# A change to a kernel

A Trainium2 kernel in Tile. Each change is traced through the code before it is run; then its result is given, and at the end why.

## The inputs

From the reference program:

~~~python
D_MODEL = 1024
BATCH = 1
SEQ = 512
DEPTH = 2
DEC_BATCH = 1
DEC_SEQ = 1024
PAST_LEN = 128
N_MIXERS = 2
N_A_LAYERS = (DEPTH + 1) // 2
N_B_LAYERS = DEPTH // 2
A_HEADS = 8
A_Q_LORA = 384
A_KV_LORA = 256
A_NOPE = 128
A_ROPE = 64
A_V = 128
A_WIDTH = A_HEADS * A_V
A_IN = A_Q_LORA + A_KV_LORA + A_ROPE + A_WIDTH
ROPE_THETA = 10000.0
Q_BLOCK = 128
B_WIDTH = 2 * D_MODEL
B_GROUPS = 8
B_GROUP_DIM = B_WIDTH // B_GROUPS
B_CHUNK = 128
B_IN = 3 * B_WIDTH
RMS_EPS = 1e-6
LN_EPS = 1e-5
kernel_name = "hybrid_mla_gmlp_encoder"
_first_inputs = setup_inputs
_narrow_inputs = setup_inputs
~~~

The reference program's inputs, by name, type and shape:

~~~text
x_prompt: float32 [1, 512, 1024]
x_sample: float32 [1, 1024, 1024]
norm_g: float32 [2, 1024]
final_g: float32 [1024]
a_w_in: float32 [1, 1024, 1728]
a_q_norm: float32 [1, 384]
a_kv_norm: float32 [1, 256]
a_w_q_up: float32 [1, 384, 1536]
a_w_kv_up: float32 [1, 256, 2048]
a_w_out: float32 [1, 1024, 1024]
b_w_in: float32 [1, 1024, 6144]
b_ln_g: float32 [1, 2048]
b_ln_b: float32 [1, 2048]
b_w_s: float32 [1, 8, 128, 128]
b_b_s: float32 [1, 8, 128]
b_w_out: float32 [1, 2048, 1024]
~~~

## The kernel

This version passes the check below. Parts that the changes do not touch are left out, as marked.

~~~python
from contextlib import ExitStack
import numpy as np
import concourse.bass as bass
import concourse.tile as tile
from concourse import mybir
from concourse.masks import make_identity
F32 = mybir.dt.float32
F32R = mybir.dt.float32r
AF = mybir.ActivationFunctionType
ALU = mybir.AluOpType
AX = mybir.AxisListType
D = 1024
KD = D // 128
TP, TS = 512, 1024
# ... lines 15 to 18 left out
C = 512
V_NG0, V_NG1, V_FG, V_QG, V_KVG, V_LG, V_LB = 0, 8, 16, 24, 27, 29, 45
N_VEC = 61
H = 384
# ... lines 23 to 25 left out
class Weights:
# ... lines 27 to 29 left out
        self.raw, self.made, self.parts = {}, {}, {}
        self.n_dma = self.n_split = 0
        self.ahead, self.dma_ahead = ahead, dma_ahead
    def _load(self, i):
        src = self.srcs[self.order[i]]
# ... lines 35 to 41 left out
        self.raw[i] = t, n
    def _split(self, i):
        made = self.made.pop(i, None)
        raw, n = made(*self.raw.pop(i, ())) if made else self.raw.pop(i)
# ... lines 46 to 69 left out
def trunk_kernel(tc, A):
# ... lines 71 to 74 left out
    def open_pool(name, side="left", **kw):
        es_p = ExitStack()
        p = es_p.enter_context(tc.tile_pool(
            name=name, bufs=1, side=side, reuse_waits="tile", **kw))
        opened[name] = es_p
        return p
    def close_pool(name):
        opened.pop(name).close()
# ... lines 83 to 90 left out
    for G in range(2):
# ... lines 92 to 100 left out
    def step(fn, *keys):
        prog.append((keys, fn))
    st = {}
    def mm_tile(name="mm"):
        return st["ps"].tile([128, C], F32, tag=st["mm"], bufs=4, name=name)
    def big_tile(name="big"):
        return st["ps"].tile([128, 2 * C], F32, tag="big", bufs=2, name=name)
    def tmp(name="tmp", dtype=F32):
        return st["tp"].tile([128, C], dtype, tag="tmp", bufs=5, name=name)
# ... lines 110 to 115 left out
    def split(hi, lo, src):
        act.copy(hi, src)
        dve.tensor_tensor(out=lo, in0=src, in1=hi.bitcast(F32), op=ALU.subtract)
# ... lines 119 to 134 left out
    def ones_mm(parts):
        ps = mm_tile("ps_n")
        pe.matmul(ps, st["onesr"], parts[0], start=True, stop=False)
        pe.matmul(ps, st["onesr"], parts[1], start=False, stop=True)
        return ps
    def norm_r(parts, n_feat, eps=RMS_EPS):
        ps = ones_mm(parts)
# ... lines 142 to 152 left out
        ps = mm_tile("ps_st")
# ... lines 154 to 159 left out
        ps = mm_tile("ps_bc")
# ... lines 161 to 164 left out
    def sq_acc(acc, src, first, on_dve=False):
# ... lines 166 to 177 left out
    def vec(i):
        return st["vec"][:, i:i + 1]
    def new_acc():
        return st["ap"].tile([128, C], F32, tag="acc", bufs=st["acc_n"], name="acc")
    def setup():
# ... lines 183 to 193 left out
        st["one"] = const.tile([128, 2], F32, name="one")
# ... lines 195 to 198 left out
        st["vec"] = const.tile([128, N_VEC], F32, name="vec")
# ... lines 200 to 202 left out
        for g in range(3):
            for k in range(KD):
                st["x1d", g, k] = st["dram"].tile([128, C], F32, name=f"x1_{g}_{k}")
# ... lines 206 to 210 left out
    class AIn:
# ... lines 212 to 231 left out
        def stats0(self, c):
            st["n0", self.b, c] = split_tmp(st.pop(("acc", self.b, c)))
# ... lines 234 to 239 left out
        def stats2(self, c):
            if self.b == "s":
                bc = bcast_rstd(st.pop(("r0", self.b, c)))
            else:
                bc = ones_mm(st.pop(("n1", self.b, c)))
# ... lines 245 to 252 left out
        def evac(self, f, c):
            b, n_ch = self.b, self.n_ch
            ps = st.pop(("aps", b, f, c))
            rbc = st["rbc", b, c]
            cc = slice(c * C, (c + 1) * C)
            if f < 5:
                if c == 0:
                    st["raw", b, f] = st["gp", b].tile(
                        [128, n_ch * C], F32, tag="g", bufs=8, name="raw")
                raw = st["raw", b, f][:, cc]
                dve.tensor_tensor(out=raw, in0=ps, in1=rbc, op=ALU.mult)
                first = f in (0, 3)
# ... lines 265 to 267 left out
            elif f == 5:
# ... lines 269 to 280 left out
                if c == 0:
                    for nm in ("krh", "krl"):
                        st[nm, b] = st["krp", b].tile([128, n_ch * C], F32R, name=nm)
# ... lines 284 to 299 left out
        def lat2(self, kv, c):
            b = self.b
            bc = (bcast_rstd if b == "s" else ones_mm)(st.pop(("l1", b, kv, c)))
            cc = slice(c * C, (c + 1) * C)
            for f in (3, 4) if kv else (0, 1, 2):
                raw = st["raw", b, f][:, cc]
# ... lines 306 to 312 left out
    def a_in_s():
        a = AIn("s", 2)
        def begin():
# ... lines 316 to 319 left out
            W = st["W"]
# ... lines 321 to 325 left out
        def mm_part(f, c, ks):
            wh, wl = st["w0"][f]
            ps = st["aps", "s", f, c]
            for k in ks:
                hh, hl = st["h", "s", k, c]
# ... lines 331 to 333 left out
        def k_step(k, c):
            def fn():
                if c == 0:
                    raw = st["W"].pool.tile([128, 384], F32, tag="w_raw", bufs=3, name="w0raw")
                    nc.sync.dma_start(out=raw, in_=A["wa0"][k])
                a.load_split(k, c, sq_on_dve=(c == 0))
                if c == 0:
                    for f in range(3):
                        split(st["w0"][f][0][:, ksl(k)], st["w0"][f][1][:, ksl(k)], raw[:, ksl(f)])
                if c == 1 and k == 0:
                    t = [big_tile(), big_tile()]
                    for f in range(3):
                        st["aps", "s", f, 1] = t[f // 2][:, (f % 2) * C:(f % 2 + 1) * C]
                if c == 0 or k < 4:
                    for f in range(3):
                        mm_part(f, c, [k])
                elif k == 7:
                    for f in range(3):
                        mm_part(f, c, range(4, 8))
# ... lines 353 to 383 left out
    def a_in_p(first):
# ... lines 385 to 388 left out
        prep = [begin] + [lambda k=k: a.load_split(k, 0) for k in range(KD)]
# ... lines 390 to 412 left out
    def attention(b, n_ch):
        T = n_ch * C
        nb = 8 if n_ch == 2 else 2
        nv = 2 * n_ch
        def begin():
            ap = st["at", b] = open_pool("att" + b)
            for nm in ("cos", "sin"):
                st[nm] = ap.tile([128, T], F32, name=nm)
                nc.sync.dma_start(out=st[nm], in_=A[nm][:, :T])
        def p_k(h, c):
            def fn():
                wh, wl = st["W"].get(("wh", h))
                ps = mm_tile()
                cc = slice(c * C, (c + 1) * C)
                mm3(ps, [(wh[:, ksl(3 + k)], wl[:, ksl(3 + k)],
                          st["lat", b, 3 + k][0][:, cc], st["lat", b, 3 + k][1][:, cc])
                         for k in range(2)])
                if c == 0:
                    st["k", h] = [st["at", b].tile([128, T], F32R, tag="k" + x, bufs=2, name="k" + x)
                                  for x in "hl"]
                split(st["k", h][0][:, cc], st["k", h][1][:, cc], ps)
            return fn, ("wh", h)
        def p_q(h, c):
            def fn():
                wh, wl = st["W"].get(("wh", h))
                ps = mm_tile()
                cc = slice(c * C, (c + 1) * C)
                mm3(ps, [(wh[:, ksl(k)], wl[:, ksl(k)],
                          st["lat", b, k][0][:, cc], st["lat", b, k][1][:, cc])
                         for k in range(3)])
                st["q", h, c] = [st["at", b].tile([128, C], F32R, tag="q" + x, bufs=2, name="q" + x)
                                 for x in "hl"]
                split(st["q", h, c][0], st["q", h, c][1], ps)
            return fn, ("wh", h)
        def p_qr(p, c):
            cc = slice(c * C, (c + 1) * C)
            def f1():
# ... lines 450 to 454 left out
                qx, qs = st["qx"], st["qs"] = tmp("qx"), tmp("qs")
                act.copy(qx, ps)
# ... lines 457 to 459 left out
            def f2():
                qx, qs = st["qx"], st["qs"]
                dve.tensor_tensor(out=qx, in0=qx, in1=st["cos"][:, cc], op=ALU.mult)
                dve.tensor_tensor(out=qs, in0=qs, in1=st["sin"][:, cc], op=ALU.mult)
            def f3():
                qr = st["qx"]
                dve.tensor_tensor(out=qr, in0=qr, in1=st["qs"], op=ALU.add)
                for e in range(2):
                    t = st["at", b].tile([128, C], F32R, tag="qr", bufs=2 + n_ch, name="qr")
                    s, o = 64 * e, 64 * (1 - e)
                    act.copy(t[s:s + 64], qr[s:s + 64])
                    dve.tensor_tensor(out=t[o:o + 64], in0=qr[s:s + 64],
                                      in1=t[s:s + 64].bitcast(F32), op=ALU.subtract)
                    st["qr", 2 * p + e, c] = t
            return [(f1, ("wp", p)), (f2,), (f3,)]
        def p_v(p, i):
            def fn():
                wh, wl = st["W"].get(("wp", p))
                ps = mm_tile()
                for e in range(2):
                    tt = ksl(2 * i + e)
                    mm3(ps[:, e * 256:(e + 1) * 256],
                        [(st["lat", b, 3 + k][0][:, tt], st["lat", b, 3 + k][1][:, tt],
                          wh[:, 384 + k * 256:640 + k * 256], wl[:, 384 + k * 256:640 + k * 256])
                         for k in range(2)])
                t = [st["at", b].tile([128, 2, 256], F32R, tag=f"v{x}{i}", bufs=1, name="v" + x)
                     for x in "hl"]
                split(t[0].rearrange("p a b -> p (a b)"), t[1].rearrange("p a b -> p (a b)"), ps)
                st["v", p, i] = t
            return fn, ("wp", p)
        def scores(i):
            h, blk = divmod(i, nb)
            s = big_tile("s")
            kh, kl = st["k", h]
            for j2 in range(2):
                qt, kc = (blk, j2) if n_ch == 2 else (2 * blk + j2, 0)
                c, o = divmod(qt, 4)
                o = ksl(o)
                cc = slice(kc * C, (kc + 1) * C)
# ... lines 499 to 501 left out
                for j, (l, r) in enumerate(terms):
# ... lines 503 to 506 left out
        def softmax1(i):
            s = st["s", i]
            sm = st["at", b].tile([128, 4, ns], F32, tag="sm", bufs=4, name="sm")
            dve.tensor_reduce(out=sm[:, 0, :], in_=s.rearrange("p (a b) -> p a b", a=ns),
                              axis=AX.X, op=ALU.max)
            dve.tensor_scalar(out=sm[:, 1, :], in0=sm[:, 0, :], scalar1=-SCALE, scalar2=None,
                              op0=ALU.mult)
            pt = st["at", b].tile([128, ns, T], F32, tag="p", bufs=2, name="p")
            for e in range(ns):
                act.activation(out=pt[:, e, :], in_=s[:, e * T:(e + 1) * T], func=AF.Exp,
                               scale=SCALE, bias=sm[:, 1, e:e + 1], accum_out=sm[:, 2, e:e + 1])
            st["p", i] = pt, sm
        def softmax2(i):
            pt, sm = st["p", i]
            dve.reciprocal(sm[:, 3, :], sm[:, 2, :])
            for e in range(ns):
                dve.tensor_scalar(out=pt[:, e, :], in0=pt[:, e, :], scalar1=sm[:, 3, e:e + 1],
                                  scalar2=None, op0=ALU.mult)
        def transp(i):
            pt = st.pop(("p", i))[0].rearrange("p a b -> p (a b)")
            out = []
            for hf in range(2):
                ps = mm_tile("pst")
                for j in range(4):
                    pe.transpose(ps[:, ksl(j)], pt[:, ksl(hf * 4 + j)], st["ident"])
                out.append(ps)
            st["pst", i] = out
        def transp_evac(i):
            for j2, ps in enumerate(st.pop(("pst", i))):
                hf, e = (j2, i % 2) if n_ch == 2 else (0, j2)
                if e == 0:
                    st["pt", hf] = [st["at", b].tile([128, 4, 256], F32R, tag=f"pt{x}{hf}", bufs=1,
                                                     name="pt" + x) for x in "hl"]
                hi, lo = (t[:, :, ksl(e)] for t in st["pt", hf])
                split(hi, lo, ps.rearrange("p (a b) -> p a b", a=4))
        def pv(ci):
            h, q2 = divmod(ci, 2 * n_ch)
            ps = mm_tile("o")[:, :256]
            oh = ksl(h % 2)
            mm3(ps, [(st["v", h // 2, kt // 2][0][:, kt % 2, oh],
                      st["v", h // 2, kt // 2][1][:, kt % 2, oh],
                      st["pt", kt // 4][0][:, kt % 4, :], st["pt", kt // 4][1][:, kt % 4, :])
                     for kt in range(4 * n_ch)])
            g = st["gate", b, h][:, q2 * 256:(q2 + 1) * 256]
            dve.tensor_tensor(out=g, in0=ps, in1=g, op=ALU.mult)
# ... lines 552 to 554 left out
        first = [(begin,)] + [p_k(0, c) for c in range(n_ch)] + [p_q(0, 0)] + p_qr(0, 0)
        first += [p_v(0, i) for i in range(nv)]
        for h in range(HEADS):
            p = h // 2
            nxt = h + 1 < HEADS
            if n_ch == 2:
                put(h, 0, p_q(h, 1))
                if h % 2 == 0:
# ... lines 563 to 565 left out
                    for i, f in enumerate(p_qr(p, 1)):
# ... lines 567 to 570 left out
                elif nxt:
# ... lines 572 to 574 left out
                    for i, f in enumerate(p_qr(p + 1, 0)):
                        put(h, 4 + i, f)
            else:
# ... lines 578 to 583 left out
                elif nxt:
# ... lines 585 to 588 left out
        def main(weave, filler):
            for i, f in weave:
                pieces.setdefault(i, []).append((f,))
            filler = list(filler)
            for i in range(n + 2):
                pc = pieces.get(i, [])
                if i >= n and filler:
                    step(*filler.pop(0))
# ... lines 597 to 605 left out
                elif n_ch == 2:
# ... lines 607 to 625 left out
            step(lambda: close_pool("att" + b))
        return first, main
    class AOut:
        def __init__(self, b, n_ch, g0):
            self.b, self.n_ch, self.g0 = b, n_ch, g0
        def split_go(self, h, c):
            t = [st["go_pool"].tile([128, C], F32R, name=f"go{x}{h}") for x in "hl"]
            cc = slice(c * C, (c + 1) * C)
            split(t[0], t[1], st["gate", self.b, h][:, cc])
            st["go", self.b, h, c] = t
        def out(self, f, c):
            g = self.g0 + c
            x = tmp("x")
# ... lines 639 to 641 left out
            mm3(ps, [(wh[:, ksl(k)], wl[:, ksl(k)], *st["go", self.b, k, c]) for k in range(KD)])
            dve.tensor_tensor(out=x, in0=ps, in1=x, op=ALU.add)
            nc.sync.dma_start(out=st["x1d", g, f], in_=x)
# ... lines 645 to 647 left out
        def stats0(self, c):
            g = self.g0 + c
            st["n1", g] = split_tmp(st.pop(("acc1", g)))
        def stats(self, c):
            g = self.g0 + c
            r = norm_r(st.pop(("n1", g)), D)
            pool_e.tensor_copy(st["r1"][:, 4 * g:4 * g + 4], r)
    def b_setup():
        bp = st["b2"] = open_pool("b2", side="right")
# ... lines 657 to 676 stand in the diff
            ones = tmp("ones")[:, :128]
            dve.memset(ones, 1.0)
            pe.matmul(rs, ones, st["wsT"][:, i * 4:(i + 1) * 4, :].rearrange("p a b -> p (a b)"),
                      start=True, stop=True)
            bs = tmp("bs")
            nc.sync.dma_start(out=bs, in_=A["bs"][:, i * C:(i + 1) * C].to_broadcast([128, C]))
            for j in range(8):
                d = 8 * i + j
                o = ksl(j // 2)
                dve.scalar_tensor_tensor(out=st["R"][:, d, :], in0=rs[:, o], scalar=vec(V_LB + d),
                                         in1=bs[:, o], op0=ALU.mult, op1=ALU.add)
        return fn
    def sums(o, x11, x12, x21, x22):
        for r, a, b, op in ((1, x21, x22, ALU.add), (0, o[1], x11, ALU.subtract),
                            (2, x11, x21, ALU.subtract), (3, x12, o[0], ALU.subtract)):
# ... lines 692 to 708 stand in the diff
        s, blk = AT[LEFT[i]]
        t = st["Sv", vu] if s else A["wv"][vu]
        return t[:, blk, kt:kt + 2, :].rearrange("p a b -> p (a b)")
    def bv_parts(G, q):
        hi, lo = st["W"].get(("bv", G, q // 2))
        o = slice(q % 2 * C, q % 2 * C + C)
        return hi[:, o], lo[:, o]
    def bu_src(G, n, j):
        w = A["wug"][n].rearrange("p a b -> p (a b)")
# ... lines 718 to 723 left out
        def m1(t, _):
            x = st["a", n, 1] = t
            o = [st["ws"].tile([128, 1024], F32, tag="su", bufs=4, name="su") for _ in range(2)]
            p = [t[:, h * C:(h + 1) * C] for t in o for h in range(2)]
            y = st.pop(("a", n, 0))
            sums(p, y[:, :C], y[:, C:], x[:, :C], x[:, C:])
            for h in range(2):
                nc.sync.dma_start(out=sd[:, h * 1024:(h + 1) * 1024], in_=o[h])
            st["su", n] = o[1]
# ... lines 733 to 735 left out
        if j == 2:
            return None, lambda: (st.pop(("su", n)), 1024)
        return None, lambda: (st.pop(("a", n, 1))[:, C:], C)
    PLACE = ((0, 0), (0, 1), (1, 0), (1, 1), (2, 0), (2, 1), (3, 0))
    def bu_key(G, n, i):
        return "bu", G, n, PLACE[i][0]
    def bu_parts(G, n, i):
# ... lines 743 to 748 stand in the diff
                r = st["r1"][:, 6 * G + 3 * h:6 * G + 3 * h + 3]
                dve.tensor_tensor(out=dg.rearrange("p (a b) -> p a b", a=3),
                                  in0=st["ident"].unsqueeze(1).to_broadcast([128, 3, 128]),
                                  in1=r.unsqueeze(2).to_broadcast([128, 3, 128]), op=ALU.mult)
                t = tmp("sh", F32R), tmp("sl", F32R)
                split(t[0][:, :H], t[1][:, :H], dg)
                st["n2", h] = t
            return fn
        def rb1(h):
            def fn():
                a, b = st.pop(("n2", h))
                ps = mm_tile("ps_n")
# ... lines 761 to 806 stand in the diff
    def bank(role):
        return st["ps"].tile([128, C], F32, tag="x" if role == "X" else "y", bufs=4, name=role)
    def chain3(ps, lhs, rhs, first, last):
        (lh, ll), (rh, rl) = lhs, rhs
        pe.matmul(ps, lh, rh, start=first, stop=False, skip_group_check=True)
        pe.matmul(ps, lh, rl, start=False, stop=False, skip_group_check=True)
        pe.matmul(ps, ll, rh, start=False, stop=last, skip_group_check=True)
    def gather(i, ps, keep, new, n, sink):
        X, Y, Z = (ps.get(r) for r in "XYZ")
        def held(src):
            t = new("t")[:, :n]
            act.copy(t, src[:, :n])
            return t
        if i == 0:
            keep["t1"] = held(X)
        elif i == 1:
            sink(0, 0, keep.pop("t1"), Y[:, :n])
        elif i == 2:
            keep["t2"] = held(X)
        elif i == 3:
            keep["t5"] = held(Z)
        elif i == 4:
            sink(1, 1, keep.pop("t5"), X[:, :n])
        elif i == 5:
            sink(0, 1, keep.pop("t2"), Z[:, :n])
        else:
            sink(1, 0, None, X[:, :n])
    def b_v(G):
        out = []
        for vu in range(2):
            banks = [{} for _ in range(3)]
            keeps = [{} for _ in range(3)]
            def sink_of(j, vu=vu):
                def sink(fi, th, held, ps):
                    tt, fc = 3 * th + j, 2 * vu + fi
# ... lines 842 to 844 left out
                    if held is not None:
                        dve.tensor_tensor(out=c, in0=ps, in1=held, op=ALU.add)
# ... lines 847 to 851 left out
            def new(_):
                return st["pv"].tile([128, C], F32, tag="t", bufs=4, name="t")
            for i in range(7):
                for k in range(4):
                    q = vu * PV + 4 * i + k
                    def fn(i=i, k=k, q=q, banks=banks, keeps=keeps, sink_of=sink_of, new=new):
                        w = bv_parts(G, q)
                        for j in range(3):
                            if k == 0 and i in (0, 1, 3):
                                banks[j][BANK[i]] = bank(BANK[i])
                            chain3(banks[j][BANK[i]], right(i, k, ksl(j)), w,
                                   k == 0 and i in (0, 1, 3), k == 3)
                        if k == 3:
                            for j in range(3):
# ... lines 866 to 879 stand in the diff
                nc.sync.dma_start(out=v, in_=st["v2d", G][:, :, p * 256:(p + 1) * 256])
                for tt in range(6):
                    dve.tensor_scalar(out=v[:, tt, :], in0=v[:, tt, :], scalar1=st["mv"][:, tt, 0:1],
                                      scalar2=st["mv"][:, tt, 3:4], op0=ALU.subtract, op1=ALU.mult)
                st["vin", p] = v
# ... lines 885 to 891 stand in the diff
                part = o[:, th * H:(th + 1) * H]
                if held is not None:
                    dve.tensor_tensor(out=part, in0=ps, in1=held, op=ALU.add)
                    if (fi, th) == (0, 1):
                        act.activation(out=o, in_=o, func=func)
                    elif fi:
                        act.activation(out=part, in_=part, func=func)
                else:
                    act.activation(out=part, in_=ps, func=func)
            for i in range(7):
                def fn(i=i):
                    wh, wl = bu_parts(G, n, i)
                    if i == 0:
                        for _ in range(2):
                            outs.append(st["pu"].tile([128, 2 * H], F32, tag="uo", bufs=6, name="uo"))
                    if i in (0, 1, 3):
                        banks[BANK[i]] = bank(BANK[i])
                    for k in range(4):
                        chain3(banks[BANK[i]][:, :H], (wh[:, ksl(k)], wl[:, ksl(k)]), right(i, k),
# ... lines 911 to 920 stand in the diff
                        pe.matmul(ps[:, ksl(j)], st["vin", p][:, 3 * h + j, ksl(e)], st["wsT"][:, p, :],
                                  start=True, stop=True)
                    dve.scalar_tensor_tensor(
                        out=sv[:, h * H:(h + 1) * H].rearrange("p (a b) -> p a b", a=3),
                        in0=ps[:, :H].rearrange("p (a b) -> p a b", a=3),
                        scalar=vec(V_LG + d),
                        in1=st["R"][:, d:d + 1, :].to_broadcast([128, 3, 128]),
                        op0=ALU.mult, op1=ALU.add)
                dve.tensor_tensor(out=u[e], in0=sv, in1=u[e], op=ALU.mult)
            return fn
        def end(p, u, g):
            def fn():
                for e in range(2):
                    dve.tensor_tensor(out=u[e], in0=u[e], in1=g[e], op=ALU.mult)
# ... lines 935 to 940 stand in the diff
            if p < 7:
# ... lines 942 to 950 stand in the diff
            while t0 < (g + 1) * C:
                G, o = divmod(t0, 2 * H)
# ... lines 953 to 961 stand in the diff
        ys = {}
        def fin0():
            st["f0"] = split_tmp(st.pop(("acc2", g)))
# ... lines 965 to 971 stand in the diff
                dve.scalar_tensor_tensor(out=y, in0=y, scalar=vec(V_FG + f), in1=bc,
                                         op0=ALU.mult, op1=ALU.mult)
                nc.sync.dma_start(out=A["y"][f][:, g * C + o.start:g * C + o.stop], in_=y)
        def half_norm(hf, sq):
            ps = mm_tile("ps_st")
            for j in range(2):
                js = ksl(2 * hf + j)
                pe.matmul(ps[:, j:j + 1], st["acc2", g][:, js], st["one"][:, 0:1],
                          start=True, stop=False)
                pe.matmul(ps[:, j:j + 1], sq[:, ksl(j)], st["one"][:, 0:1], start=False, stop=True)
# ... lines 982 to 984 left out
        def half_scale(hf):
            r = st.pop("hr")
# ... lines 987 to 990 left out
            scale_out(ps[:, :HC], slice(hf * HC, hf * HC + HC))
        def out(f, u, key, o):
            n = o.stop - o.start
            wh, wl = st["W"].get(key)
            if u == 0:
                st["ops", f] = mm_tile()
                st["xr", f] = tmp("xr")
                nc.sync.dma_start(out=st["xr", f][:, :n], in_=st["x1d", g, f][:, o])
# ... lines 999 to 1017 stand in the diff
                hf = o.start // HC
                if (f, hf) in ((6, 0), (7, 1)):
                    a = st["acc2", g][:, o]
                    pool_e.tensor_tensor(out=a, in0=a, in1=sq, op=ALU.add)
                else:
                    st["hsq"] = sq
        todo = [(f, "wbo", slice(0, C)) for f in range(KD)]
        if last:
            lo, hi = slice(0, HC), slice(HC, C)
            todo[6:] = [(6, "wbo", lo), (7, "wbo", lo), (7, "wbo", hi), (6, "wbo2", hi)]
        todo = [(i, *t, u) for i, t in enumerate(todo) for u in range(2)]
        todo[1], todo[2] = todo[2], todo[1]
        for i, f, nm, o, u in todo:
                key = (nm, f, u)
                step(lambda a=(f, u, key, o): out(*a), key)
                if i == 8:
                    step((lambda: half_norm(0, st["hsq"])) if u == 0 else lambda: half_scale(0))
                for e in extra[:1]:
                    step(e)
                extra = extra[1:]
# ... lines 1038 to 1044 stand in the diff
    a_in_s()
    first_s, main_s = attention("s", 2)
    first_p, main_p = attention("p", 1)
    steps(first_s)
    prep_p, mm_p = a_in_p(first_p)
    weave = [(57 + (0 if i == 0 else min(1 + (i - 1) * 6 // 8, 7)), f) for i, f in enumerate(prep_p)]
    main_s(weave, [mm_p[0], mm_p[2]])
    steps(mm_p[1:2] + mm_p[3:])
    out_s, out_p = AOut("s", 2, 0), AOut("p", 1, 2)
    def open_out0():
        close_pool("inp")
        st["go_pool"] = st["ap"] = open_pool("outs0", side="right")
        st["acc_n"] = 2
    step(open_out0)
    weave = [(2 + i, lambda i=i: out_s.split_go(i, 0)) for i in range(KD)]
    main_p(weave, [(lambda f=f: out_s.out(f, 0), ("wao", f)) for f in range(2)])
    def open_out1():
# ... lines 1062 to 1067 stand in the diff
    for f in range(KD):
# ... lines 1069 to 1074 stand in the diff
                step(lambda: st.update(go_pool=st["op"]))
# ... lines 1076 to 1145 stand in the diff
            pass
    seq, live = [], []
    inst = {}
    prog2 = []
    for keys, fn in prog:
        ks = []
        for k in keys:
            if k not in live:
                live.append(k)
                if len(live) > 4:
                    live.pop(0)
# ... lines 1157 to 1159 left out
        prog2.append((ks, fn))
# ... lines 1161 to 1163 left out
    for keys, fn in prog2:
        if "W" in st:
            W = st["W"]
# ... lines 1167 to 1171 left out
        fn()
    for name in list(opened)[::-1]:
        close_pool(name)
# ... lines 1175 to 1181 left out
def _layout(I):
    def kp(w):
        return w.reshape(-1, 128, w.shape[-1]).transpose(1, 0, 2)
    def flat(a):
        return a.reshape(a.shape[:-2] + (-1,))
    A = {}
    A["xs"] = I["x_sample"][0].T.reshape(KD, 128, TS)
    A["xp"] = I["x_prompt"][0].T.reshape(KD, 128, TP)
# ... lines 1190 to 1192 left out
    A["wa0"] = np.ascontiguousarray(kp(wi[:, :384]).transpose(1, 0, 2))
    A["wa"] = np.stack([flat(kp(wi[:, f * 128:(f + 1) * 128])) for f in range(14)])
    wq = I["a_w_q_up"][0].reshape(384, HEADS, 192)
    wkv = I["a_w_kv_up"][0].reshape(256, HEADS, 256)
    A["wh"] = np.stack([np.concatenate([flat(kp(wq[:, h, :128])), flat(kp(wkv[:, h, :128]))], -1)
                        for h in range(HEADS)])
    A["wp"] = np.stack([np.concatenate(
# ... lines 1200 to 1203 left out
    A["wao"] = np.stack([flat(kp(wo[:, f * 128:(f + 1) * 128])) for f in range(8)])
    wb = I["b_w_in"][0]
    def blocks(w):
        n = w.shape[-1] // 2
        return w.reshape(2, 4, 128, 2, n).transpose(2, 3, 0, 1, 4).reshape(128, 4, 4, n)
    A["wv"] = np.stack([blocks(wb[:, 2048 + c * 1024:2048 + (c + 1) * 1024]) for c in range(2)])
    A["wug"] = np.stack([flat(blocks(wb[:, c + p * 256:c + (p + 1) * 256]))
                         for p in range(8) for c in (0, 4096)])
    wo = I["b_w_out"][0]
    A["wbo"] = np.stack([np.stack([
        flat(kp(wo[u * 1024:(u + 1) * 1024, f * 128:(f + 1) * 128])) for u in range(2)])
        for f in range(8)])
    A["wst"] = I["b_w_s"][0].transpose(2, 0, 1)
    A["bs"] = I["b_b_s"][0].reshape(1, 1024)
    A["vec"] = np.concatenate([v.reshape(-1, 128).T for v in (
        I["norm_g"][0], I["norm_g"][1], I["final_g"], I["a_q_norm"][0], I["a_kv_norm"][0],
        I["b_ln_g"][0], I["b_ln_b"][0])], 1)
    A["cos"], A["sin"] = _tables()
    return {k: np.ascontiguousarray(v) for k, v in A.items()}
def kernel(**inputs):
# ... lines 1224 to 1227 left out
    A = {k: nc.dram_tensor(k, a.shape, mybir.dt.from_np(a.dtype), kind="ExternalInput").ap()
         for k, a in arrays.items()}
    A["y"] = nc.dram_tensor("y", (KD, 128, TS + TP), F32, kind="ExternalOutput").ap()
    with tile.TileContext(nc) as tc:
        trunk_kernel(tc, A)
# ... lines 1233 to 1235 left out
~~~

## The check

Each version is built for the chip and then run in the instruction-level simulator with its race detector on. The run must end, and the outputs must be finite and agree with the reference within bounds. A version can fail by a data race, a semaphore race, a deadlock, NaN or inf, wrong values, a read of memory that it has not written, or a refusal by the build. The simulator fills memory that was never written with NaN and refuses most reads of bytes that still belong to an earlier tile. Tile gives a tile its slot at its first write; tiles of one tag take their slots in the order in which the code first writes them, while other ready work may be reordered; a deadlock over slots is found when the kernel is built. The race detector takes semaphore waits and drains, with what follows from them, as order. Queue order serves between TensorE's matmuls and transposes, except in the row-tile case below; on another engine it does not order a compute instruction's write after an earlier compute instruction's read, whatever the distance. It also counts as data races, when nothing orders them, two engines on one PSUM bank and 32-partition quadrant, reads included; two matmuls from different row tiles of one tiling mode into one bank and quadrant; and two Pool instructions in which different Q7 cores both read or both write the same 16 partitions, the cores being counted from each operand's start partition. A wait on an engine's compute instruction covers its earlier compute instructions. Most reads of SBUF or PSUM bytes last written under another tensor's name are refused, padding included.

## Change 1, to the kernel above

~~~diff
--- before.py
+++ after.py
@@ -657,20 +657,21 @@
         st["wsT"] = bp.tile([128, 8, 128], F32, name="wsT")
         nc.sync.dma_start(out=st["wsT"], in_=A["wst"])
         st["R"] = bp.tile([128, 16, 128], F32, name="R")
+        st["mv"] = bp.tile([128, 16, 4], F32, name="mv")
         st["h2a"] = open_pool("h2a", side="right")
-        st["ws"] = open_pool("ws", side="right")
         st["hq"] = open_pool("hq", side="right")
+    def b_dram():
         dp = st["dram"]
         for vu in range(2):
             st["Sv", vu] = dp.tile([128, 4, 4, C], F32, name=f"sv{vu}")
         for i in range(16):
             st["Su", i] = dp.tile([128, 4, C], F32, name=f"su{i}")
+        for k in range(KD):
+            st["yd", k] = dp.tile([128, C], F32, name=f"yd{k}")
         for G in range(2):
             st["v2d", G] = dp.tile([128, 6, 2048], F32, name=f"v2d{G}")
             for d in range(16):
                 st["sd", G, d] = dp.tile([128, 2 * H], F32, name=f"sd{G}_{d}")
-            for k in range(4):
-                st["gbd", G, k] = dp.tile([128, 3 * H], F32, name=f"gbd{G}_{k}")
     def b_bias(i):
         def fn():
             rs = mm_tile("rs")
@@ -692,17 +693,17 @@
             dve.tensor_tensor(out=o[r], in0=a, in1=b, op=op)
     def w_sums(u):
         def fn():
-            vu, kt = divmod(u, 4)
-            raw, sm = ([st["ws"].tile([128, 2, C], F32, tag="su", bufs=4, name=nm) for _ in range(2)]
-                       for nm in ("ws_raw", "ws_sum"))
-            for h in range(2):
-                nc.sync.dma_start(out=raw[h], in_=A["wv"][vu][:, 2 * h:2 * h + 2, kt, :])
-            sums([sm[r // 2][:, r % 2] for r in range(4)], *(raw[b // 2][:, b % 2] for b in range(4)))
-            for h in range(2):
-                nc.sync.dma_start(out=st["Sv", vu][:, 2 * h:2 * h + 2, kt, :], in_=sm[h])
+            vu, kt, hf = u // 8, u // 2 % 4, u % 2
+            o = slice(hf * 256, hf * 256 + 256)
+            t = st["ws"].tile([128, 4, 256], F32, tag="ws", bufs=2, name="ws")
+            nc.sync.dma_start(out=t, in_=A["wv"][vu][:, :, kt, o])
+            for r, a, b, op in ((3, 2, 3, ALU.add), (2, 0, 2, ALU.subtract),
+                                (0, 3, 0, ALU.subtract), (1, 1, 0, ALU.subtract)):
+                dve.tensor_tensor(out=t[:, r, :], in0=t[:, a, :], in1=t[:, b, :], op=op)
+            nc.sync.dma_start(out=st["Sv", vu][:, :, kt, o], in_=t)
         return fn
     AT = {"A11": (0, 0), "A12": (0, 1), "A22": (0, 3),
-          "S2": (1, 0), "S1": (1, 1), "S3": (1, 2), "S4": (1, 3)}
+          "S2": (1, 0), "S4": (1, 1), "S3": (1, 2), "S1": (1, 3)}
     def bv_src(n):
         vu, j = divmod(2 * n, PV)
         i, kt = divmod(j, 4)
@@ -743,6 +744,19 @@
         o = slice(PLACE[i][1] * C, PLACE[i][1] * C + C)
         return [t[:, o] for t in st["W"].get(bu_key(G, n, i))]
     def b_prep(G):
+        Q = {}
+        def load():
+            for k in range(4):
+                Q[k] = st["hq"].tile([128, 4, H], F32, name=f"hQ{k}")
+                for j in range(2):
+                    t0, t1 = 2 * H * G, 2 * H * (G + 1)
+                    while t0 < t1:
+                        g, o = divmod(t0, C)
+                        h, q = divmod(t0 - 2 * H * G, H)
+                        n = min(C - o, H - q, t1 - t0)
+                        nc.sync.dma_start(out=Q[k][:, j + 2 * h, q:q + n],
+                                          in_=st["x1d", g, k + 4 * j][:, o:o + n])
+                        t0 += n
         def rb0(h):
             def fn():
                 dg = tmp("dg")[:, :H]
@@ -761,46 +775,54 @@
                 pe.matmul(ps[:, :H], st["onesr"], a[:, :H], start=True, stop=False)
                 pe.matmul(ps[:, :H], st["onesr"], b[:, :H], start=False, stop=True)
                 if h == 0:
-                    st["rbc1"] = st["hq"].tile([128, 2 * H], F32, tag="rbc", bufs=1, name="rbc")
-                act.copy(st["rbc1"][:, h * H:(h + 1) * H], ps[:, :H])
+                    st["rbc1"] = st["hq"].tile([128, 2, H], F32, name="rbc")
+                act.copy(st["rbc1"][:, h, :], ps[:, :H])
             return fn
-        def one(k):
-            def fn():
-                Q = st["hq"].tile([128, 7, H], F32, tag="hQ", bufs=1, name="hQ")
+        def split_to(k, dst, j, src):
+            n = src.shape[1]
+            hl = [t[:, j * H:(j + n) * H].rearrange("p (a b) -> p a b", a=n) for t in st[dst, k]]
+            split(hl[0], hl[1], src)
+        def first(k):
+            def fn():
+                q = Q[k]
                 for j in range(2):
-                    x = st["hq"].tile([128, 2 * H], F32, tag="hx", bufs=1, name="hx")
-                    t0 = 2 * H * G
-                    while t0 < 2 * H * (G + 1):
-                        g, o = divmod(t0, C)
-                        n = min(C - o, 2 * H * (G + 1) - t0)
-                        nc.sync.dma_start(out=x[:, t0 - 2 * H * G:t0 - 2 * H * G + n],
-                                          in_=st["x1d", g, k + 4 * j][:, o:o + n])
-                        t0 += n
                     dve.scalar_tensor_tensor(
-                        out=Q[:, j:j + 5:4, :], in0=x.rearrange("p (a b) -> p a b", a=2),
-                        scalar=vec(V_NG1 + k + 4 * j),
-                        in1=st["rbc1"].rearrange("p (a b) -> p a b", a=2),
+                        out=q[:, j:j + 3:2, :], in0=q[:, j:j + 3:2, :],
+                        scalar=vec(V_NG1 + k + 4 * j), in1=st["rbc1"],
                         op0=ALU.mult, op1=ALU.mult)
-                for o, a, b in ((3, 4, 0), (2, 5, 3), (4, 5, 4), (6, 1, 2)):
-                    dve.tensor_tensor(out=Q[:, o, :], in0=Q[:, a, :], in1=Q[:, b, :], op=ALU.subtract)
-                nc.sync.dma_start(out=st["gbd", G, k], in_=Q[:, 4:7, :].rearrange("p a b -> p (a b)"))
-                hl = [st["h2a"].tile([128, 4 * H], F32R, tag=f"ga{e}{k}", bufs=1, name="ga" + e)
-                      for e in "hl"]
-                split(hl[0], hl[1], Q[:, 0:4, :].rearrange("p a b -> p (a b)"))
-                st["ga", k] = hl
+                st["ga", k] = [st["h2a"].tile([128, 4 * H], F32R, tag=f"ga{e}{k}", bufs=1, name="ga" + e)
+                               for e in "hl"]
+                split_to(k, "ga", 0, q[:, 0:2, :])
             return fn
-        return [rb0(0), rb0(1), rb1(0), rb1(1)] + [one(k) for k in range(4)]
-    def b_prep2(G):
-        def one(k):
-            def fn():
-                x = st["h2b"].tile([128, 3 * H], F32, tag="gbx", bufs=1, name="gbx")
-                nc.sync.dma_start(out=x, in_=st["gbd", G, k])
-                hl = [st["h2b"].tile([128, 3 * H], F32R, tag=f"gb{e}{k}", bufs=1, name="gb" + e)
-                      for e in "hl"]
-                split(hl[0], hl[1], x)
-                st["gb", k] = hl
+        def second(k):
+            def fn():
+                q = Q[k]
+                dve.tensor_tensor(out=q[:, 2, :], in0=q[:, 3, :], in1=q[:, 2, :], op=ALU.subtract)
+                dve.tensor_tensor(out=q[:, 0, :], in0=q[:, 2, :], in1=q[:, 0, :], op=ALU.add)
+                split_to(k, "ga", 2, q[:, 0:1, :])
             return fn
-        return [one(k) for k in range(4)]
+        def third(k):
+            def fn():
+                q = Q[k]
+                x = tmp("t1")[:, :H].unsqueeze(1)
+                dve.tensor_tensor(out=x, in0=q[:, 3:4, :], in1=q[:, 0:1, :], op=ALU.subtract)
+                split_to(k, "ga", 3, x)
+            return fn
+        def fourth(k):
+            def fn():
+                q = Q[k]
+                st["gb", k] = [st["h2b"].tile([128, 3 * H], F32R, tag=f"gb{e}{k}", bufs=1, name="gb" + e)
+                               for e in "hl"]
+                split_to(k, "gb", 0, q[:, 2:4, :])
+            return fn
+        def fifth(k):
+            def fn():
+                q = Q[k]
+                dve.tensor_tensor(out=q[:, 1, :], in0=q[:, 1, :], in1=q[:, 0, :], op=ALU.subtract)
+                split_to(k, "gb", 2, q[:, 1:2, :])
+            return fn
+        return [load] + [rb0(0), rb0(1), rb1(0), rb1(1)], [
+            [f(k) for k in range(4)] for f in (first, second, third, fourth, fifth)]
     def right(i, k, o=slice(0, H)):
         t, j = (st["ga", k], i) if i < 4 else (st["gb", k], i - 4)
         return [a[:, j * H + o.start:j * H + o.stop] for a in t]
@@ -866,14 +888,14 @@
                                 gather(i, banks[j], keeps[j], new, C, sink_of(j))
                     out.append((fn, ("bv", G, q // 2)))
         def norm():
-            mv = st["mv"] = st["b2"].tile([128, 8, 4], F32, tag="mv", bufs=1, name="mv")
+            mv = st["mv"]
             for tt in range(6):
                 dve.bn_aggr(out=mv[:, tt, 0:2], in_=st.pop(("bn", tt)).rearrange("p a b -> p (a b)"))
             dve.tensor_scalar(out=mv[:, :6, 2], in0=mv[:, :6, 1], scalar1=LN_EPS, scalar2=None, op0=ALU.add)
             pool_e.tensor_tensor(out=mv[:, :6, 3], in0=mv[:, :6, 2], in1=st["mhalf"], op=ALU.pow)
         out.append((norm,))
         return out
-    def b_ug(G):
+    def b_ug(G, early):
         def load_v(p):
             def fn():
                 v = st["pu"].tile([128, 6, 256], F32, tag="vin", bufs=2, name="vin")
@@ -885,7 +907,7 @@
             return fn
         def new(_):
             return st["pu"].tile([128, H], F32, tag="t", bufs=4, name="t")
-        def unit(n, func, outs):
+        def unit(n, func, outs, woven=()):
             banks, keep = {}, {}
             def sink(fi, th, held, ps):
                 o = outs[fi]
@@ -911,10 +933,14 @@
                                k == 0 and i in (0, 1, 3), k == 3)
                     gather(i, banks, keep, new, H, sink)
                 step(fn, bu_key(G, n, i))
+                for s in woven[i:i + 1]:
+                    step(s)
+        def new_sv():
+            return st["pu"].tile([128, 2 * H], F32, tag="sv", bufs=2, name="sv")
         def mix(p, u, e):
             def fn():
                 d = 2 * p + e
-                sv = st["pu"].tile([128, 2 * H], F32, tag="sv", bufs=2, name="sv")
+                sv = st.pop("sv0", None) or new_sv()
                 for h in range(2):
                     ps = bank("sv")
                     for j in range(3):
@@ -935,6 +961,7 @@
                     nc.sync.dma_start(out=st["sd", G, 2 * p + e], in_=u[e])
             return fn
         step(load_v(0))
+        step(lambda: st.update(sv0=new_sv()))
         for p in range(8):
             u, g = [], []
             unit(2 * p, AF.Gelu, u)
@@ -942,9 +969,9 @@
                 step(load_v(p + 1))
             for e in range(2):
                 step(mix(p, u, e))
-            unit(2 * p + 1, AF.Silu, g)
+            unit(2 * p + 1, AF.Silu, g, early if p == 7 else ())
             step(end(p, u, g))
-    def s_load(g, d):
+    def s_load(g, d, pre=0):
         def fn():
             x = tmp("s")
             t0 = g * C
@@ -953,9 +980,11 @@
                 n = min(2 * H - o, (g + 1) * C - t0)
                 nc.sync.dma_start(out=x[:, t0 - g * C:t0 - g * C + n], in_=st["sd", G, d][:, o:o + n])
                 t0 += n
-            hl = [st["po"].tile([128, C], F32R, tag=f"s{e}{d}", bufs=1, name="s" + e) for e in "hl"]
+            hl = [st["pre"].tile([128, C], F32R, name=f"s{e}{d}") if d < pre else
+                  st["po"].tile([128, C], F32R, tag="s" + e, bufs=24 if g else 15, name="s" + e)
+                  for e in "hl"]
             split(hl[0], hl[1], x)
-            st["sf", d] = hl
+            st["sf", g, d] = hl
         return fn
     def b_out(g, extra, last):
         HC = C // 2
@@ -965,7 +994,18 @@
         def fin1():
             st["fr"] = norm_d(norm_r(st.pop("f0"), D))
         def fin2():
-            scale_out(ones_mm(st.pop("fr")), slice(0, C))
+            bc = ones_mm(st.pop("fr"))
+            if g == 0:
+                st["bc0"] = st["hq"].tile([128, C], F32, name="bc0")
+                act.copy(st["bc0"], bc)
+            else:
+                scale_out(bc, slice(0, C))
+        def fin3(f):
+            y = tmp("y")
+            nc.sync.dma_start(out=y, in_=st["yd", f])
+            dve.scalar_tensor_tensor(out=y, in0=y, scalar=vec(V_FG + f), in1=st["bc0"],
+                                     op0=ALU.mult, op1=ALU.mult)
+            nc.sync.dma_start(out=A["y"][f][:, :C], in_=y)
         def scale_out(bc, o):
             for f in range(KD):
                 y = ys[f // 4][:, f % 4, o]
@@ -999,19 +1039,24 @@
             ps = st["ops", f][:, :n]
             for kk in range(KD):
                 k = 8 * u + kk
-                sh, sl = (t[:, o] for t in st["sf", k])
+                sh, sl = (t[:, o] for t in st["sf", g, k])
                 pe.matmul(ps, wh[:, ksl(kk)], sh, start=(k == 0), stop=False)
                 pe.matmul(ps, wh[:, ksl(kk)], sl, start=False, stop=False)
                 pe.matmul(ps, wl[:, ksl(kk)], sh, start=False, stop=(k == 15))
             if u == 1:
-                if f // 4 not in ys:
-                    ys[f // 4] = st["po"].tile([128, 4, C], F32, tag="y", bufs=min(g, 1) * 2 + 2, name="y")
-                y = ys[f // 4][:, f % 4, o]
+                if g == 0:
+                    y = tmp("y")
+                elif f // 4 not in ys:
+                    ys[f // 4] = st["po"].tile([128, 4, C], F32, tag="y", bufs=4, name="y")
+                if g:
+                    y = ys[f // 4][:, f % 4, o]
                 dve.tensor_tensor(out=y, in0=ps, in1=st["xr", f][:, :n], op=ALU.add)
                 if f == 0:
                     st["acc2", g] = new_acc()
                 if n == C:
                     sq_acc(st["acc2", g], y, f == 0)
+                    if g == 0:
+                        nc.sync.dma_start(out=st["yd", f], in_=y)
                     return
                 sq = tmp("sq")[:, :n]
                 act.activation(out=sq, in_=y, func=AF.Square)
@@ -1038,7 +1083,7 @@
         if last:
             step(lambda: half_norm(1, st["hsq"]))
             step(lambda: half_scale(1))
-        return fin0, fin1, fin2
+        return [fin0, fin1, fin2] + [lambda f=f: fin3(f) for f in range(KD if g == 0 else 0)]
     def steps(lst):
         for s in lst:
             step(*s)
@@ -1062,6 +1107,9 @@
         close_pool("latp")
         st["op"] = open_pool("outp")
         st["go_pool"] = open_pool("outs1")
+        st["ws"] = open_pool("ws")
+        b_dram()
+    sums_v = [w_sums(u) for u in range(16)]
     step(open_out1)
     for h in range(KD):
         step(lambda h=h: out_s.split_go(h, 1))
@@ -1069,6 +1117,9 @@
         for c in range(2):
             if f > 1 or c:
                 step(lambda f=f, c=c: out_s.out(f, c), ("wao", f))
+                for _ in range(2 if f in (3, 4) and c else 1):
+                    if sums_v:
+                        step(sums_v.pop(0))
             if f == 7:
                 step(lambda: out_s.stats0(0)) if c == 0 else step(lambda: out_s.stats(0))
             if f == 2 and c == 0:
@@ -1076,70 +1127,81 @@
             if f > 1 and c or f > 5:
                 step(lambda i=(f - 2 if c else f): out_p.split_go(i, 0))
     def end_out_s():
+        close_pool("ws")
         close_pool("outs1")
-        st["ap"] = st["op"]
     step(end_out_s)
-    prep = [b_setup, b_bias(0), b_bias(1)] + b_prep(0) + [w_sums(i) for i in range(4)]
+    step(lambda: out_s.stats0(1))
+    def open_prep():
+        close_pool("outs0")
+        close_pool("gates")
+        b_setup()
+        st["ap"], st["acc_n"] = st["hq"], 1
+    step(open_prep)
+    head, kinds = b_prep(0)
+    rest = sum(kinds[1:], [])
+    woven = [[lambda: out_s.stats(1), head[0]], head[1:3], head[3:5]] + [[f] for f in kinds[0]] + [rest[:2]]
     for f in range(KD):
         step(lambda f=f: out_p.out(f, 0), ("wao", f))
-        if f == 0:
-            step(lambda: out_s.stats0(1))
-        if f == 1:
-            step(lambda: out_s.stats(1))
-            step(lambda: (close_pool("outs0"), close_pool("gates")))
-        for _ in range(3 if f else 0):
-            if prep:
-                step(prep.pop(0))
-    for f in prep:
-        step(f)
-    step(lambda: out_p.stats0(0))
-    step(lambda: out_p.stats(0))
+        for s in woven[f]:
+            step(s)
+    rest = rest[2:]
     def open_b():
-        close_pool("hq")
         close_pool("outp")
         close_pool("gatep")
         close_pool("psum")
         st["ps"], st["mm"] = open_pool("psumb", space=bass.MemoryType.PSUM), "y"
     def open_in():
-        st["h2b"] = open_pool("h2b", side="right")
+        st["pre"] = open_pool("pre")
+        st["h2b"] = open_pool("h2b")
         st["pv"] = open_pool("pv")
     def open_ug(G):
         close_pool("pv")
         st["pu"] = open_pool("pu")
+    def open_su(G):
+        close_pool("hq")
+        if G == 0:
+            st["ws"] = open_pool("ws", side="right")
     def open_out(G):
         close_pool("pu")
         close_pool("h2b")
         if G == 0:
             close_pool("ws")
-        st["po"] = st["ap"] = open_pool("po")
-        st["acc_n"] = 1 + G
-        if G == 0:
-            st["hq"] = open_pool("hq2", side="right")
+            st["hq"] = open_pool("hq", side="right")
+        else:
+            close_pool("h2a")
+            close_pool("b2")
+        st["po"] = open_pool("po")
+        st["ap"], st["acc_n"] = st["po"] if G else st["hq"], 1 + G
     def close_out():
-        close_pool("hq2")
         close_pool("po")
+        close_pool("pre")
     step(open_b)
-    todo_w = list(range(4, 8))
+    late = {1: lambda: out_p.stats0(0), 5: lambda: out_p.stats(0), 33: b_bias(0), 37: b_bias(1)}
     for G in range(2):
         step(open_in)
-        v, prep2 = b_v(G), b_prep2(G)
-        for i, s in enumerate(v):
+        for i, s in enumerate(b_v(G)):
             step(*s)
-            if i % 4 == 3 and prep2:
-                step(prep2.pop(0))
-            if G == 0 and i % 4 == 1 and todo_w:
-                step(w_sums(todo_w.pop(0)))
+            if rest:
+                step(rest.pop(0))
+            if i in late:
+                step(late[i])
+            if i == 30:
+                step(lambda G=G: open_su(G))
         step(lambda G=G: open_ug(G))
-        b_ug(G)
+        npre = (1, 3)[G]
+        b_ug(G, [s_load(G, d, npre) for d in range(npre)])
         step(lambda G=G: open_out(G))
-        for g in ((0,), (1, 2))[G]:
-            for d in range(16):
-                step(s_load(g, d))
-            fin = b_out(g, b_prep(1) if g == 0 else (list(fin) if g == 2 else []), g == 2)
-            if g == 0:
-                for f in fin:
-                    step(f)
-                step(close_out)
+        for d in range(npre, 16):
+            step(s_load(G, d, npre))
+        if G == 0:
+            head, kinds = b_prep(1)
+            fin = b_out(0, [lambda: (head[0](), head[1](), head[2]())] + head[3:] + sum(kinds[:3], []), False)
+            rest = sum(kinds[3:], [])
+            step(close_out)
+            late = {2 + 2 * i: f for i, f in enumerate(fin)}
+        else:
+            fin = b_out(1, [s_load(2, d) for d in range(16)], False)
+            b_out(2, fin, True)
     order = []
     for keys, _ in prog:
         for k in keys:
~~~

### Trace

1. Hunks in order.
   - `b_setup` adds `mv` and drops `ws`. `b_dram` makes the DRAM tiles and adds `yd`.
   - `w_sums` works in place on a [128,4,256] tile, tag `ws`, bufs=2, 16 units. `AT` swaps S1 and S4.
   - `b_prep` loads `hQ0..3` once and returns five kinds of pieces; `gbd` goes.
   - `norm` reuses `mv`. `unit` takes woven steps; `mix` may take `sv0`.
   - `s_load` uses pool `pre` or tags `sh`/`sl` with 15 or 24 bufs, key `("sf", g, d)`.
   - `b_out(0)` keeps y in `tmp` and `yd`, with `fin3` scaling later.
   - The driver moves pools, `stats`, `b_bias` and the weight sums.

2. Are the weight sums right in their new blocks? Blocks 0..3 hold A11, A12, A21, A22. (3,2,3,ADD) gives block 3 = A21+A22 = S1. (2,0,2) gives A11-A21 = S3. (0,3,0) gives S1-A11 = S2. (1,1,0) gives A12-S2 = S4. `AT` says S2 0, S4 1, S3 2, S1 3, which agrees. The printed part of `bu_src` keeps `sums` with its own o[0], o[1] order and its own `Su`, so the swap does not reach it there. Units u=0..15 give vu=u//8, kt=u//2%4, hf=u%2, so every [kt, half] of both `Sv` is written. Places to run: 14 steps with `f > 1 or c`, plus one more at f=3 and f=4 with c=1, giving 16.

3. Are the activation terms right? With index j+2h: q0=B11, q1=B21, q2=B12, q3=B22. The slice `j:j+3:2` gives {0,2} and {1,3}. `first` writes ga 0,1 = B11, B21. `second`: q2=B22-B12, q0=q2+B11, formerly T2 = B22-(B12-B11): the same. `third`: B22-T2 = B12-B11, old block 3. `fourth`: gb 0,1 = (B22-B12, B22), old 4,5. `fifth`: B21-T2, old 6. Later kinds read q0 and q2 only after `second`, so no overwritten value is needed.

4. Do they precede their readers? For G=0, `rest` has 16 entries and two run in `woven[7]`. Steps 0,1 finish `second`, 2..5 `third`, 6..9 `fourth`, 10..13 `fifth`. `right` first reads ga 2 at step 8, ga 3 at 12, gb 0 at 16, gb 2 at 24. For G=1 the first three kinds sit in `b_out(0)`: 1+2+12 = 15 extras in 16 steps. `fourth` and `fifth` take steps 0..7 and need gb from step 16.

5. Does `load` cover Q? G=1: t0=768 gives g=1, o=256, h=0, q=0, n=256; then 1024: g=2, o=0, q=256, n=128; then 1152: o=128, h=1, q=0, n=384. Each block gets 384 columns. `r1` columns 8..11 come from `stats(0)` of out_p at G=0 step 5, before the G=1 `rb0`.

6. Pool nesting. Right: b2, h2a, hq; at step 30 hq closes and ws opens above h2a; `open_out(0)` closes ws and opens hq; G=1 step 30 closes hq, then h2a, b2 close in order. Left: pre, h2b, pv/pu, then po above pre. The early `ws` lies above `outs1` and closes first. Does anything in hq outlive step 30? G=0: acc ends at step 1, Q at 13. G=1: the eleven fins occupy 2..22, `bc0` last at 22. `bu_src` takes `su` tiles from ws only near key 30, while step 30 is at key 15 of 28. These hold.

7. `tmp` has five slots. In `b_out(0)`, after step 0: xr0, sh0, sl0, dg1, sh1 fill them and sl1 has none. dg1 cannot go before sl1 is written. Is this a cycle? sh0 and sl0 are freed by `rb1(0)`'s two matmuls, which read only those and `onesr` and write a `y` bank; the order in that tag is ops0, ops1, ps_n, three of four. ops1 needs weights and `sf`, no tmp slot. So ready work frees two slots and sl1 proceeds. Then xr0, sh1, sl1, xr1, y0 make five; adding y0 frees xr0.
   In the out_p loop four `n2` tiles are held while `out(2)` has x, and a square tile may wait. Again `rb1(0)` does not depend on it and frees two. The `sq_acc` body is left out, but one tmp is covered.

8. `sh`/`sl` counts. G=0: d=1..15 needs 15, exact. G=1: d=3..15 takes 13, and s_load(2,0..10) brings it to 24. s_load(2,11..15) need five slots. Step 14 is (f=7,u=0), the last reader of k=3..7, five tiles. Until then s11, s12, s13 hold three tmps, beside xr7 at step 14; its matmuls take no blocked slot. The five slots come free without a cycle.

9. PSUM. `late` at 5 and 33, and fin1 at 4, run while three Y banks are held in tag `y`; one of four is left. `ones_mm` takes one; matmul cannot read PSUM, so a following statistics matmul needs an SBUF copy first, which frees it. The lines 142 to 164 are left out. `b_bias` takes one bank. Tile pairs of engines on one bank are ordered by tile dependencies.

10. Early `s_load` runs inside unit 15 and reads `sd[G,0..2]`, written by `end` for p=0,1. For G=1 it also reads G=0's `sd`, all written. `yd[f]` is written at u=1 and read by `fin3` under its name; `bc0` is written in fin2 before. `mv` is rewritten by `norm` in G=1 after the first use, tracked as a tile.
    `sv0` is only a handle until its first write; its truth value is taken by `or`, and no printed line makes it false.

11. Space, relative. b_ug G=0: ws 16384 + pre 4096 + h2b 36864 against 16384+41472 before: smaller. b_v G=1: hq 31744 + pre 12288 + h2b 36864 = 80896 plus pv, against the passing 57856 plus pu 43008 = 100864; about 20 KB is left for pv, which shows 8192 for `t`, other tiles hidden. Output G=1: po 98304+32768+4096 plus pre 12288 = 147456, without h2a and b2; before, 102400+49152+12416 = 163968. The early `ws` pool adds 8192 to the out_s phase, its total not formed.

12. Weighing: the algebra, coverage and nesting close. The riskiest place is the tmp slots in `b_out(0)` with both `rb0` in one step; `rb1(0)`'s matmuls, independent of the blocked tile, close it. Hidden pv space and the hidden norm lines leave some doubt. The forecast is a pass.

Verdict before the run: it passes the check (chance of passing: 77 in 100).

### Result

The version passed the check. It also gave the right result on a Trainium2 chip.

## Why change 1 passed

A near version read memory that it had not written, or went out of bounds:

~~~text
RuntimeError: Attempt to read data for sbuf tensor gah_12415 (id: 1664) accessed memory that's potentially conflicting with
  - gah_8559 (line 793, 
~~~

From that version to this one:

~~~diff
--- before.py
+++ after.py
@@ -1196,5 +1196,5 @@
         if G == 0:
             head, kinds = b_prep(1)
-            fin = b_out(0, head + sum(kinds[:3], []), False)
+            fin = b_out(0, [lambda: (head[0](), head[1](), head[2]())] + head[3:] + sum(kinds[:3], []), False)
             rest = sum(kinds[3:], [])
             step(close_out)
~~~

The easiest break is the count of extras in `b_out(0)`. Its loop runs 8 `f` times 2 `u` = 16 steps. Each takes one piece through `for e in extra[:1]` and `extra = extra[1:]`; nothing printed after the loop runs what is left.

This version passes one merged lambda, `head[3:]` (2) and `sum(kinds[:3], [])` (12): 15 pieces, so all run.

The near version passed `head` (5) plus 12 = 17, and the last, `third(3)`, was silently dropped. `first` had created new G=1 tiles under `tag=f"ga{e}{k}", bufs=1`, and `first` and `second` had filled blocks 0 to 2. Block 3 for k=3 was never written in the new tile. `right(3, 3)` slices the `ga` pair at that block, whose bytes still belonged to the G=0 tile. That fits the refused read of `gah_12415` against `gah_8559`; that k is 3 follows from the code, as the message does not give it.

The rule comes from the code (one extra per step, the rest dropped) and from the check (no reading of bytes of an earlier tile). G=0 escapes because its pieces go through `woven` and `rest`. `b_out(1)` passes exactly 16 loads for 16 steps.

The trace in hindsight. Step 4 decided it: `1+2+12 = 15 extras in 16 steps`, with each block written before `right` reads it. It did not say that a 17th piece would vanish, and step 12 called the `tmp` slots the riskiest place instead; the near run points to the extras count. Step 9 rests on left-out lines (`BANK` and the norm bodies), step 6 on unprinted prefetch depth for `near key 30`, and steps 7 and 8 partly on the left-out `sq_acc`. The pass settles the doubts about slots, hidden `pv` space and the out_s phase total for the build and simulator, and the chip gave the right result.

To carry over. When pieces are woven into a loop that takes one per step and keeps no remainder, compare the list's length with the trip count, and check that the last piece's tile block is written before it is read in a reused one-buffer tag.
